# A change to a kernel

A Trainium2 kernel in raw Bass. Each change is traced through the code before it is run; then its result is given, and at the end why.

## The inputs

From the reference program:

~~~python
D_MODEL = 1024
BATCH = 1
SEQ = 512
DEPTH = 1
D_MIX = D_MODEL
D_POOL = D_MIX // 2
POOL_WINDOWS = (2, 4, 8, 16)
N_POOL_GROUPS = len(POOL_WINDOWS)
POOL_GROUP = D_POOL // N_POOL_GROUPS
D_SSM = D_MIX - D_POOL
SSM_GROUP = 16
N_SSM_GROUPS = D_SSM // SSM_GROUP
SSM_STATE = 64
N_DIR = 2
DT_MIN = 0.001
DT_MAX = 0.1
N_EXPERT_GROUPS = 4
EXPERTS_PER_GROUP = 8
TOP_K_IN_GROUP = 2
D_EXPERT = D_MODEL // 4
D_PLE = 256
RMS_EPS = 1e-6
kernel_name = 'hymba_pool_s5_hmoe_block'
F32 = jnp.float32
~~~

The reference program's inputs, by name, type and shape:

~~~text
x: float32 [1, 512, 1024]
p: float32 [1, 1, 512, 256]
g_mix: float32 [1, 1024]
w_in: float32 [1, 1024, 1024]
pool_w: float32 [1, 4, 128, 128]
pool_scale: float32 [1, 512]
ssm_a_re: float32 [1, 2, 32, 64]
ssm_a_im: float32 [1, 2, 32, 64]
ssm_log_dt: float32 [1, 2, 32]
ssm_b_re: float32 [1, 2, 32, 64, 16]
ssm_b_im: float32 [1, 2, 32, 64, 16]
ssm_c_re: float32 [1, 2, 32, 16, 64]
ssm_c_im: float32 [1, 2, 32, 16, 64]
ssm_d: float32 [1, 512]
glu_w: float32 [1, 512, 512]
glu_b: float32 [1, 512]
w_out: float32 [1, 1024, 1024]
g_ffn: float32 [1, 1024]
router_grp_w: float32 [1, 1024, 4]
router_grp_b: float32 [1, 4]
router_exp_w: float32 [1, 4, 1024, 8]
router_exp_b: float32 [1, 4, 8]
exp_w_gate: float32 [1, 4, 8, 1024, 256]
exp_w_up: float32 [1, 4, 8, 1024, 256]
exp_w_down: float32 [1, 4, 8, 256, 1024]
g_ple: float32 [1, 1024]
ple_gate_w: float32 [1, 1024, 1024]
ple_gate_b: float32 [1, 1024]
ple_proj_w: float32 [1, 256, 1024]
g_final: float32 [1024]
~~~

## The kernel

This version passes the check below. Parts that the changes do not touch are left out, as marked.

~~~python
from contextlib import ExitStack
import concourse.bass as bass
import numpy as np
from concourse import mybir
ALU = mybir.AluOpType
ACT = mybir.ActivationFunctionType
AX = mybir.AxisListType
F32 = mybir.dt.float32
I32 = mybir.dt.int32
P = 128
T = 512
DM = 1024
NT = T // P
KC = DM // P
DP = 512
WINDOWS = (2, 4, 8, 16)
PAD = 8
PW_ = T + 2 * PAD
G = 32
CH = 16
NS = 64
L = 8
NCH = T // L
GB = 8
NB = G // GB
# ... lines 26 to 28 left out
DE = 256
DPLE = 256
EPS = 1e-6
CAP = 64
ROUNDS = T // CAP
PIECE = 2048
NPIECE = 18
# ... lines 36 to 59 left out
    half = (np.arange(P) // CAP).astype(np.float32)[:, None]
# ... lines 61 to 63 left out
C_ID, C_TRI, C_ONE, C_EDGE, C_NUM, C_LOW, C_PAIR, C_HALF, C_PLACE, C_END = (
    0, 128, 256, 384, 448, 480, 488, 496, 497, 625)
def at(t, parts, off, dims):
    p0, p1 = parts
    width = t.shape[1]
    return bass.AP(t, p0 * width + off, [[width, p1 - p0]] + [list(d) for d in dims])
def dr(a, off, dims):
    return bass.AP(a.tensor, off, [list(d) for d in dims])
def least(eng, sem, value):
    if isinstance(value, int) and value <= 0:
        return
    eng.wait_ge(sem, value)
class Chain:
    def __init__(self, eng, sem):
        self.eng, self.sem, self.n = eng, sem, 0
    def do(self, ins):
        ins.then_inc(self.sem, 1)
        self.n += 1
        return self.n
    def settle(self):
        self.eng.wait_ge(self.sem, self.n)
def build(nc, A, out):
    ctx = ExitStack()
    with ctx:
        def sb(name, width, dt=F32):
            return ctx.enter_context(nc.sbuf_tensor(name, [P, width], dt))
        def sem(name):
            return ctx.enter_context(nc.semaphore(name))
        def scratch(name, shape, dt=F32):
            return nc.dram_tensor(name, shape, dt, kind="Internal").ap()
        ALL = (0, P)
        FWD, BWD = (0, NS), (NS, P)
        ring = sb("ring", 12 * PIECE)
        h = sb("h", NT * DM)
        big = sb("big", KC * DM)
        ut = sb("ut", KC * T)
        moe = sb("moe", 6144)
        zbuf = sb("zbuf", NB * T + 4 * PW_)
        cst = sb("cst", C_END)
        rw = sb("rw", KC * (NG + NE))
        vec = sb("vec", 24 + 12)
        small = sb("small", 64 + 8 * G)
# ... lines 106 to 116 left out
        vrow = sb("vrow", P)
        bank = [ctx.enter_context(nc.psum_tensor(f"bank{k}", [P, 512], F32)) for k in range(8)]
        V_MIX, V_FFN, V_PLE, V_POOL, V_D, V_GLU = 0, 8, 16, 24, 28, 32
        S_SS, S_RS, S_EPS, S_W1, S_W2, S_SS2, S_RS2, S_SS3, S_RS3, S_SS4, S_RS4, S_WARM = (
            0, 4, 8, 12, 16, 20, 24, 28, 32, 36, 40, 44)
        S_A2, S_T1, S_T2 = 64, 64 + 4 * G, 64 + 6 * G
        R_CW, R_CWN = 0, 4608
        R_U = 9216
        R_BB, R_BBI = R_U + 2048, R_U + 2048 + 528
        R_CL = R_BB + 1056
        R_W = R_CL + 1024
# ... lines 128 to 144 stand in the diff
        XG = ((moe, M_XG), (moe, M_XG + DM), (ut, 2 * DM), (ut, 3 * DM))
        Z_SSM, Z_POOL = 0, NB * T
        Q = {}
        q = 0
        for name, n in (("gm", NT), ("d4", NT * 4), ("e4", NT * 4), ("gs", NT), ("gp", NT),
# ... lines 150 to 154 left out
                        ("pa", 2 * NT * 32), ("pb", 2 * NT * 32), ("r1", NT), ("r2", NT), ("e1", NT), ("e2", NT), ("mx", 1)):
            Q[name] = q
# ... lines 157 to 163 stand in the diff
        pairs_d = scratch("pairs_d", [4 * T, DM // 2])
        ld_c, ld_small, ld_vec, ld_win0, ld_win1, ld_b, ld_craw, ld_poolw = (
            sem(n) for n in ("ld_c", "ld_small", "ld_vec", "ld_win0", "ld_win1", "ld_b", "ld_craw", "ld_poolw"))
        ld_x = [sem(f"ld_x{t}") for t in range(NT)]
        ld_wout0, ld_wout1, ld_glu, ld_ppw, ld_wple, ld_fin = (
            sem(n) for n in ("ld_wout0", "ld_wout1", "ld_glu", "ld_ppw", "ld_wple", "ld_fin"))
        gu_ready = [sem(f"gu_ready{k}") for k in range(NPIECE // 3)]
        down_ready = [sem(f"down_ready{k}") for k in range(NPIECE // 3)]
        dve_step, pool_step = sem("dve_step"), sem("pool_step")
# ... lines 173 to 193 stand in the diff
        d4_done, df_done, ex_done, mask_done, rank_ps, place_done, tbl_ps, slot_done, tbl_filled, tbl_set, idx_done = (
            sem(n) for n in ("d4_done", "df_done", "ex_done", "mask_done", "rank_ps", "place_done", "tbl_ps", "slot_done",
# ... lines 196 to 205 left out
        comb, r_done, gate_ps, gate_in, gate_sb, gated, fin_done = (
            sem(n) for n in ("comb", "r_done", "gate_ps", "gate_in", "gate_sb", "gated", "fin_done"))
        stored = sem("stored")
        ident = at(cst, ALL, C_ID, [[1, P]])
# ... lines 210 to 219 stand in the diff
        def place(p):
# ... lines 221 to 223 left out
        E_WPLE, E_PPW, E_PIN, E_PPT = 6 * PIECE, 10 * PIECE, 11 * PIECE, 11 * PIECE + NT * DPLE
# ... lines 225 to 232 left out
        def vcol(c):
            return at(vec, ALL, c, [[1, 1]])
# ... lines 235 to 242 left out
        def weights(eng, p):
            slot = p % NPIECE // 3
            load_piece(eng, p // 3, p % 3, place(p), gu_ready[slot] if p % 3 < 2 else down_ready[slot])
        @block.sync
        def _(sp):
# ... lines 248 to 276 stand in the diff
            sp.dma_start(at(moe, ALL, M_PW, [[P, 4], [1, P]]),
                         dr(A["pool_w"], 0, [[P, P], [P * P, 4], [1, P]])).then_inc(ld_poolw, 16)
# ... lines 279 to 288 left out
            for m in range(NB):
                sp.wait_ge(zs_done, m + 1)
                for g in range(GB):
                    sp.dma_start(dr(z_d, (m * GB + g) * NCH, [[G * NCH, CH], [CH * G * NCH, L], [1, NCH]]),
                                 at(zbuf, (CH * g, CH * g + CH), Z_SSM + m * T, [[NCH, L], [1, NCH]])
                                 ).then_inc(zs_stored, 16)
# ... lines 295 to 334 stand in the diff
                weights(sp, p)
# ... lines 336 to 383 left out
        def _(act):
            def copy(o, i, signal):
# ... lines 386 to 398 stand in the diff
                act.wait_ge(ss_done, t + 1)
                act.activation(at(small, ALL, S_RS + t, [[1, 1]]), at(small, ALL, S_SS + t, [[1, 1]]), ACT.Sqrt,
                               bias=at(small, ALL, S_EPS, [[1, 1]]), scale=1.0 / DM).then_inc(rms_root, 1)
            act.wait_ge(ld_small, 64)
            act.activation(at(ring, (0, G), R_LAM + 2 * P + 2, [[1, 2]]), at(ring, (0, G), R_LAM + 2 * P, [[1, 2]]),
# ... lines 404 to 419 stand in the diff
                     at(bank[m % 2], ALL, 0, [[L, NCH], [1, L]]), zs_done)
# ... lines 421 to 432 left out
            def wt_out(b):
                for hb in range(2):
# ... lines 435 to 437 left out
                    for ri in range(2):
                        copy(at(moe, ALL, M_WT + (b % 2) * 2048 + ri * 1024 + hb * 512, [[1, 512]]),
# ... lines 440 to 520 stand in the diff
                act.activation(at(moe, (0, CAP), M_SG, [[1, DE]]), at(bank[1 + e % 2], (0, CAP), 0, [[1, DE]]),
                               ACT.Silu).then_inc(sg_sb, 1)
# ... lines 523 to 576 left out
        def _(dve):
            own = Chain(dve, dve_step)
            def tt(o, a, b, op):
                return dve.tensor_tensor(o, a, b, op)
            def seq(ins):
                own.do(ins)
                own.settle()
# ... lines 584 to 606 left out
            seq(dve.scalar_tensor_tensor(lam(5), lam(6), -TP2, lam(5), ALU.mult, ALU.add))
# ... lines 608 to 614 stand in the diff
            seq(tt(lam(10), are, are, ALU.mult))
# ... lines 616 to 631 left out
            seq(tt(lam(6), lam(6), lam(7), ALU.subtract))
# ... lines 633 to 640 stand in the diff
                by = lo + n - 1
# ... lines 642 to 661 left out
            own.do(dve.tensor_copy(at(small, ALL, S_A2 + 2 * G, [[1, G]]), grid(pi + 8 * G, [[1, G]])))
# ... lines 663 to 679 stand in the diff
                    if b:
                        dve.wait_ge(wt_ps, 2 * b + hb - 1)
                    g0 = b * GB + hb * 4
                    gsc = [[P, 4], [CH, L], [1, CH]]
# ... lines 684 to 695 left out
                    own.settle()
# ... lines 697 to 710 stand in the diff
                tt(t2, a_im2, grid(prev, [[G, 2], [1, G]]), ALU.mult).then_inc(scan_a, 1)
                dve.wait_ge(scan_a, n * 3 + 1)
                tt(grid(new, [[1, 2 * G]]), grid(new, [[1, 2 * G]]), at(lanes, ALL, PS_T1, [[1, 2 * G]]),
                   ALU.add).then_inc(scan_a, 1)
                dve.wait_ge(scan_a, n * 3 + 3)
# ... lines 716 to 736 stand in the diff
                   at(ring, ALL, R_YC + m * T, [[NCH, L], [1, NCH]]), ALU.mult).then_inc(cat_done, 1)
# ... lines 738 to 950 left out
        def _(pool):
            own = Chain(pool, pool_step)
            def seq(ins):
                own.do(ins)
                own.settle()
# ... lines 956 to 960 left out
            for off in (0, PAD + T):
# ... lines 962 to 967 stand in the diff
                own.settle()
                seq(pool.tensor_copy(at(ring, FWD, pc, [[1, 9 * G]]), at(ring, FWD, pw, [[1, 9 * G]])))
# ... lines 970 to 996 stand in the diff
                while n < w:
                    width = PW_ - 2 * n + 1
                    dst = M_PT + k * PW_
# ... lines 1000 to 1008 left out
                                              ALU.mult))
# ... lines 1010 to 1016 stand in the diff
                pool.tensor_tensor(hv, hv, at(moe, ALL, M_PT + (n % 2) * 512, [[1, 512]]), ALU.add
# ... lines 1018 to 1091 left out
        def _(pe):
            def mm(o, a, b, start, stop, loose=False):
                return pe.matmul(o, a, b, start=start, stop=stop, skip_group_check=loose)
# ... lines 1095 to 1103 stand in the diff
                pe.wait_ge(xn_done, t + 1)
                for j in range(KC):
                    last = pe.transpose(bank[j][:, t * P:(t + 1) * P], at(moe, ALL, M_XN + t * DM + j * P, [[1, P]]),
# ... lines 1107 to 1111 left out
            pe.wait_ge(lam_done, 1)
            for k, src in enumerate((12, 13, 14, 15)):
# ... lines 1114 to 1120 stand in the diff
            pe.transpose(bank[6][:, 0:12], at(vrow, (0, 12), 0, [[1, P]]), at(cst, (0, 12), C_ID, [[1, 12]])
                         ).then_inc(c_ps, 1)
# ... lines 1123 to 1135 stand in the diff
                least(pe, e_done, 4 * b)
                for ri in range(2):
                    for g in range(GB):
                        last = mm(bank[B_E + ri][:, g * NCH:(g + 1) * NCH],
                                  at(moe, ALL, M_WT + (b % 2) * 2048 + ri * 1024 + g * P, [[1, P]]),
                                  rv(R_U + (b * GB + g) * NCH, NCH), True, True)
                last.then_inc(e_ps, 1)
            def w_rows(b):
                for hb in range(2):
                    pe.wait_ge(w_built, 2 * b + hb + 1)
                    least(pe, wt_done, 2 * (2 * b + hb))
                    for ri in range(2):
                        for g in range(4 * hb, 4 * hb + 4):
                            last = pe.transpose(bank[B_WT + ri][:, (g % 4) * P:(g % 4 + 1) * P],
# ... lines 1150 to 1190 stand in the diff
                for c in chunks:
                    if n == 0 and c >= 4:
                        pe.wait_ge(cat_done, c - 3)
                    last = mm(bank[dst][:, :], at(ut, ALL, c * T + t * P, [[1, P]]),
                              at(big, ALL, c * DM + half * 512, [[1, 512]]), c == chunks[0], c == chunks[-1])
                return last
            def wout0(n):
                least(pe, wo0_sb, n - 2)
# ... lines 1199 to 1241 stand in the diff
                for j in range(KC):
                    last = pe.transpose(bank[2 * t + j // 4][:, (j % 4) * P:(j % 4 + 1) * P],
# ... lines 1244 to 1394 left out
~~~

## The check

Each version is built for the chip and then run in the instruction-level simulator with its race detector on. The run must end, and the outputs must be finite and agree with the reference within bounds. A version can fail by a data race, a semaphore race, a deadlock, NaN or inf, wrong values, a read of memory that it has not written, or a refusal by the build. The simulator fills memory that was never written with NaN and refuses most reads of bytes that still belong to an earlier tile.

## Change 1, to the kernel above

~~~diff
--- before.py
+++ after.py
@@ -128,17 +128,19 @@
         R_T = R_W + 2048
         R_X = R_T + 4096
         R_CRAW = R_CW
+        R_K = R_W
         R_PW = R_T
         R_PC = R_PW + 18 * G
-        R_COEF = R_PC + 18 * G
-        R_TMP = R_COEF + 2 * G
+        R_CS, R_CD = R_PC + 27 * G, R_PC + 27 * G + 512
+        R_TMP = R_CD + 512
         R_GLU = R_T
         R_Y = R_U
         R_YC = R_X
         R_ZG = R_X + 2048
         R_LAM = R_X
         R_BRAW = R_X + 2560
-        assert R_TMP + 2 * 1152 <= R_X and R_X + 65 * 64 <= 12 * PIECE
+        assert R_TMP + 1152 <= R_X and R_X + 65 * 64 <= 12 * PIECE
+        B_KB, KB = 0, 48
         M_WT, M_XO, M_XN = 0, 0, 0
         M_PT, M_PW = 4096, 4096 + 2 * PW_
         M_XT, M_HG, M_SG, M_HT, M_XG = 0, 2048, 2176, 2432, 4096
@@ -157,7 +159,6 @@
             q += n
         assert q <= 4096
         z_d = scratch("z_d", [P, G * NCH])
-        y_d = scratch("y_d", [P, G * NCH])
         k_d = scratch("k_d", [G * CH, 15 * CH])
         v_d = scratch("v_d", [T, DM])
         tbl_d = scratch("tbl_d", [T * NE, 1], I32)
@@ -173,21 +174,21 @@
         ss_done, rms_root, rstd_done, turned_ps, ut_done = (
             sem(n) for n in ("ss_done", "rms_root", "rstd_done", "turned_ps", "ut_done"))
         xn_done, vec_done = sem("xn_done"), sem("vec_done")
-        c_ps, c_done, lam_dt, lam_arg, lam_exp, lam_red, lam_sin, lam_done, lam_ps, lam_lane = (
+        c_ps, c_done, lam_dt, lam_arg, lam_exp, lam_red, lam_sin, lam_done, lam_ps = (
             sem(n) for n in ("c_ps", "c_done", "lam_dt", "lam_arg", "lam_exp", "lam_red", "lam_sin",
-                             "lam_done", "lam_ps", "lam_lane"))
+                             "lam_done", "lam_ps"))
+        ld_gain, kb_done = sem("ld_gain"), sem("kb_done")
         pow_done, pin_done = sem("pow_done"), sem("pin_done")
         win_ps, zs_done, zs_stored = sem("win_ps"), sem("zs_done"), sem("zs_stored")
         u_ready = [sem(f"u_ready{m}") for m in range(NB)]
-        yc_ready = [sem(f"yc_ready{m}") for m in range(NB)]
         w_built, wt_ps, wt_done, e_ps, e_done = (
             sem(n) for n in ("w_built", "wt_ps", "wt_done", "e_ps", "e_done"))
         cw_built, k_ps, k_done, k_stored, toep_ready, tu_done = (
             sem(n) for n in ("cw_built", "k_ps", "k_done", "k_stored", "toep_ready", "tu_done"))
         zp_ps, zp_done, diff_done, a_ps, a_done, wo0_ps, wo0_sb, wo0_done = (
             sem(n) for n in ("zp_ps", "zp_done", "diff_done", "a_ps", "a_done", "wo0_ps", "wo0_sb", "wo0_done"))
-        scan_a, scan_b, xo_re, xo_im, y_ps, y_sb, y_stored = (
-            sem(n) for n in ("scan_a", "scan_b", "xo_re", "xo_im", "y_ps", "y_sb", "y_stored"))
+        scan_a, scan_b, xo_fwd, xo_bwd, y_ps, y_even, y_odd, yt_ps = (
+            sem(n) for n in ("scan_a", "scan_b", "xo_fwd", "xo_bwd", "y_ps", "y_even", "y_odd", "yt_ps"))
         yd_done, zg_done, glu_ps, gate_done, cat_done, wo1_ps, h_done = (
             sem(n) for n in ("yd_done", "zg_done", "glu_ps", "gate_done", "cat_done", "wo1_ps", "h_done"))
         v_done, v_stored, log_ps, logit_sb = sem("v_done"), sem("v_stored"), sem("log_ps"), sem("logit_sb")
@@ -210,10 +211,14 @@
         ident32 = at(cst, (0, 32), C_ID, [[1, 32]])
         B_PIN, B_TMP, B_WT, B_E = 2, 3, 4, 6
         PS_A2, PS_T1, PS_T2 = 0, 4 * G, 6 * G
-        K_FWD, K_BWD, K_MID = 0, 1, 2
+        K_BANK = (4, 5, 6, 7, 2, 0)
         Y_BANK, A_BANK = (0, 1, 2, 4), (5, 6, 7)
-        def k_place(hh, dst):
-            return (4 + 2 * hh, 0) if dst == K_FWD else (5 + 2 * hh, 0) if dst == K_BWD else (4 + 2 * hh, 448)
+        YT_BANK, G_BANK = (3, 0, 5, 1), (2, 4, 7, 6)
+        XO_CUT = (0, 12, 24, 36, 48, 58, NCH)
+        ZP_ORDER, M_ORDER = (3, 2, 1, 0), (0, 2, 1, 3)
+        def y_split(b):
+            return (at(ring, ALL, R_Y + b // 2 * 2 * T + b % 2 * 4 * CH, [[CH, 4], [P, L], [1, CH]]),
+                    at(bank[Y_BANK[b]], ALL, 0, [[P, 4], [CH, L], [1, CH]]))
         PP_BANK = (0, 2, 6, 7)
         ROOT3 = tuple(NT + t + 1 for t in range(NT))
         ROOT4 = tuple(2 * NT + t + 1 for t in range(NT))
@@ -248,29 +253,24 @@
             sp.dma_start(cst[:, :], A["consts"]).then_inc(ld_c, 16)
             for t in range(NT):
                 sp.dma_start(at(h, ALL, t * DM, [[1, DM]]), x_d[t * P:(t + 1) * P, :]).then_inc(ld_x[t], 16)
-            for n, name in enumerate(("ssm_a_re", "ssm_a_im")):
-                sp.dma_start(at(ring, (0, G), R_LAM + n * P, [[NS, 2], [1, NS]]),
-                             dr(A[name], 0, [[NS, G], [G * NS, 2], [1, NS]])).then_inc(ld_small, 16)
-            for d in range(2):
-                sp.dma_start(at(ring, (0, G), R_LAM + 2 * P + d, [[1, 1]]),
-                             dr(A["ssm_log_dt"], d * G, [[1, G], [1, 1]])).then_inc(ld_small, 16)
             sp.dma_start(at(big, ALL, 0, [[DP, KC], [1, DP]]),
                          dr(A["w_in"], DP, [[KC * DM, P], [DM, KC], [1, DP]])).then_inc(ld_win0, 16)
-            for n, name in enumerate(("g_mix", "g_ffn", "g_ple")):
-                sp.dma_start(at(vec, ALL, 8 * n, [[1, KC]]), dr(A[name], 0, [[KC, P], [1, KC]])).then_inc(ld_vec, 16)
-            for n, name in enumerate(("pool_scale", "ssm_d", "glu_b")):
-                sp.dma_start(at(vrow, (4 * n, 4 * n + 4), 0, [[1, P]]),
-                             dr(A[name], 0, [[P, 4], [1, P]])).then_inc(ld_vec, 16)
+            for n, name in enumerate(("ssm_b_re", "ssm_b_im")):
+                for d in range(2):
+                    sp.dma_start(at(ring, (d * NS, d * NS + NS), R_BRAW + n * G * CH, [[CH, G], [1, CH]]),
+                                 dr(A[name], d * G * NS * CH, [[CH, NS], [NS * CH, G], [1, CH]])
+                                 ).then_inc(ld_b, 16)
             for n, name in enumerate(("ssm_c_re", "ssm_c_im")):
                 for d in range(2):
                     sp.dma_start(at(ring, ALL, R_CRAW + n * 4 * P + d * NS, [[P, NB], [1, NS]]),
                                  dr(A[name], d * G * CH * NS, [[NS, P], [GB * CH * NS, NB], [1, NS]])
                                  ).then_inc(ld_craw, 16)
-            for n, name in enumerate(("ssm_b_re", "ssm_b_im")):
-                for d in range(2):
-                    sp.dma_start(at(ring, (d * NS, d * NS + NS), R_BRAW + n * G * CH, [[CH, G], [1, CH]]),
-                                 dr(A[name], d * G * NS * CH, [[CH, NS], [NS * CH, G], [1, CH]])
-                                 ).then_inc(ld_b, 16)
+            for n, name in enumerate(("pool_scale", "ssm_d", "glu_b")):
+                sp.dma_start(at(vrow, (4 * n, 4 * n + 4), 0, [[1, P]]),
+                             dr(A[name], 0, [[P, 4], [1, P]])).then_inc(ld_vec, 16)
+            for n, name in enumerate(("g_ffn", "g_ple")):
+                sp.dma_start(at(vec, ALL, 8 + 8 * n, [[1, KC]]), dr(A[name], 0, [[KC, P], [1, KC]])
+                             ).then_inc(ld_vec, 16)
             sp.dma_start(at(big, ALL, KC * DP, [[DP, KC], [1, DP]]),
                          dr(A["w_in"], 0, [[KC * DM, P], [DM, KC], [1, DP]])).then_inc(ld_win1, 16)
             sp.wait_ge(turned_ps, 1)
@@ -295,40 +295,34 @@
                 sp.wait_ge(zs_stored, 16 * GB * (m + 1))
                 sp.dma_start(at(ring, ALL, R_U + m * T, [[1, T]]),
                              dr(z_d, m * T, [[G * NCH, P], [1, T]])).then_inc(u_ready[m], 16)
-            sp.wait_ge(win_ps, NB)
+            sp.wait_ge(zp_ps, NB)
+            sp.dma_start(at(big, ALL, 4 * DM, [[DM, 4], [1, DM]]),
+                         dr(A["w_out"], 4 * P * DM, [[DM, P], [P * DM, 4], [1, DM]])).then_inc(ld_wout1, 16)
+            sp.wait_ge(k_ps, 6)
             sp.dma_start(at(big, ALL, 0, [[DM, 4], [1, DM]]),
                          dr(A["w_out"], 0, [[DM, P], [P * DM, 4], [1, DM]])).then_inc(ld_wout0, 16)
+            sp.wait_ge(k_done, 6)
             for hh in range(2):
-                sp.wait_ge(k_done, 3 * (hh + 1))
-                for q in range(4):
-                    sp.dma_start(dr(k_d, (hh * 16 + q) * CH * 15 * CH,
-                                    [[15 * CH, CH], [4 * CH * 15 * CH, 4], [1, 15 * CH]]),
-                                 at(ring, (32 * q, 32 * q + CH), R_W + hh * 960, [[240, 4], [1, 240]])
+                for row, slot, lag, n in ((0, 1, 8, 7), (CH, 2, 0, 7), (2 * CH, 0, 7, 1)):
+                    p0 = hh * NS + row
+                    sp.dma_start(dr(k_d, hh * 16 * CH * 15 * CH + lag * CH,
+                                    [[15 * CH, CH], [CH * 15 * CH, 16], [1, n * CH]]),
+                                 at(ring, (p0, p0 + CH), R_K + slot * CH, [[9 * CH, 16], [1, n * CH]])
                                  ).then_inc(k_stored, 16)
-            sp.wait_ge(k_stored, 16 * 8)
+            sp.wait_ge(k_stored, 16 * 6)
             sp.wait_ge(cw_built, NB)
             for s in range(L):
                 sp.dma_start(at(ring, (CH * s, CH * s + CH), R_T, [[P, G], [1, P]]),
                              dr(k_d, (L - 1 - s) * CH, [[15 * CH, CH], [CH * 15 * CH, G], [1, P]])
                              ).then_inc(toep_ready, 16)
-            sp.wait_ge(zp_ps, NB)
-            sp.dma_start(at(big, ALL, 4 * DM, [[DM, 4], [1, DM]]),
-                         dr(A["w_out"], 4 * P * DM, [[DM, P], [P * DM, 4], [1, DM]])).then_inc(ld_wout1, 16)
             sp.wait_ge(tu_done, 1)
             sp.dma_start(at(ring, ALL, R_GLU, [[DP, 4], [1, DP]]),
                          dr(A["glu_w"], 0, [[DP, P], [P * DP, 4], [1, DP]])).then_inc(ld_glu, 16)
-            sp.wait_ge(xo_re, 4)
-            sp.wait_ge(xo_im, 4)
-            for m in range(NB):
-                sp.wait_ge(y_sb, m + 1)
-                sp.dma_start(dr(y_d, m * T, [[G * NCH, P], [1, T]]),
-                             at(ring, ALL, R_Y + m * T, [[1, T]])).then_inc(y_stored, 16)
-                sp.wait_ge(y_stored, 16 * (m + 1))
-                for g in range(GB):
-                    sp.dma_start(at(ring, (CH * g, CH * g + CH), R_YC + m * T, [[NCH, L], [1, NCH]]),
-                                 dr(y_d, (m * GB + g) * NCH, [[G * NCH, CH], [CH * G * NCH, L], [1, NCH]])
-                                 ).then_inc(yc_ready[m], 16)
-            for p in range(6):
+            sp.wait_ge(y_ps, NB)
+            for p in range(4):
+                weights(sp, p)
+            sp.wait_ge(yt_ps, NB)
+            for p in range(4, 6):
                 weights(sp, p)
             sp.wait_ge(cat_done, NB)
             for p in range(6, 12):
@@ -386,13 +380,20 @@
                 act.activation(o, i, ACT.Copy).then_inc(signal, 1)
             def mean_root(src, junk, ss, t, done):
                 act.activation(junk, src, ACT.Square, accum_out=at(small, ALL, ss + t, [[1, 1]])).then_inc(done, 1)
-            def warm(k):
-                act.activation(at(small, ALL, S_WARM + k, [[1, 1]]), at(small, ALL, S_EPS, [[1, 1]]), ACT.Sqrt)
+            def warm(k, function=ACT.Sqrt):
+                act.activation(at(small, ALL, S_WARM + k, [[1, 1]]), at(small, ALL, S_EPS, [[1, 1]]), function)
             def take(j, gain):
                 act.activation(at(ut, ALL, j * T, [[1, T]]), bank[j][:, :], ACT.Copy, scale=vcol(gain + j)
                                ).then_inc(ut_done, 1)
+            act.dma_start(at(vec, ALL, V_MIX, [[1, KC]]), dr(A["g_mix"], 0, [[KC, P], [1, KC]])).then_inc(ld_gain, 16)
+            for n, name in enumerate(("ssm_a_re", "ssm_a_im")):
+                act.dma_start(at(ring, (0, G), R_LAM + n * P, [[NS, 2], [1, NS]]),
+                              dr(A[name], 0, [[NS, G], [G * NS, 2], [1, NS]])).then_inc(ld_small, 16)
+            for d in range(2):
+                act.dma_start(at(ring, (0, G), R_LAM + 2 * P + d, [[1, 1]]),
+                              dr(A["ssm_log_dt"], d * G, [[1, G], [1, 1]])).then_inc(ld_small, 16)
             act.wait_ge(eps_set, 1)
-            warm(0)
+            warm(0, ACT.Sqrt)
             for t in range(NT):
                 act.wait_ge(ld_x[t], 16)
                 mean_root(at(h, ALL, t * DM, [[1, DM]]), at(moe, ALL, M_XN + t * DM, [[1, DM]]), S_SS, t, ss_done)
@@ -404,16 +405,14 @@
                            ACT.Exp).then_inc(lam_dt, 1)
             act.wait_ge(lam_arg, 1)
             act.activation(lam(4), lam(3), ACT.Exp).then_inc(lam_exp, 1)
-            act.wait_ge(turned_ps, 1)
-            act.wait_ge(ld_vec, 96)
-            for j in range(0, KC, 2):
-                take(j, V_MIX)
+            warm(1, ACT.Sin)
             act.wait_ge(lam_red, 1)
             act.activation(lam(8), lam(7), ACT.Sin).then_inc(lam_sin, 1)
             act.activation(lam(9), lam(7), ACT.Sin, scale=0.5).then_inc(lam_sin, 1)
-            act.wait_ge(lam_ps, 1)
-            copy(at(ring, ALL, R_PW + G, [[9 * G, 2], [1, G]]), at(bank[7], ALL, 0, [[G, 2], [1, G]]), lam_lane)
-            copy(at(ring, ALL, R_COEF, [[1, 2 * G]]), bank[7][:, 64:128], lam_lane)
+            act.wait_ge(turned_ps, 1)
+            act.wait_ge(ld_gain, 16)
+            for j in range(0, KC, 2):
+                take(j, V_MIX)
             def zs_out(m):
                 act.wait_ge(win_ps, m + 1)
                 copy(at(zbuf, ALL, Z_SSM + m * T, [[1, NCH], [NCH, L]]),
@@ -440,81 +439,91 @@
                              bank[B_WT + ri][:, :], wt_done)
             def e_out(b):
                 act.wait_ge(e_ps, b + 1)
-                for ri in range(2):
-                    src = bank[B_E + ri]
-                    copy(at(ring, FWD, R_X + 64 + ri * G + b * GB, [[1, GB], [64, NCH]]),
-                         at(src, FWD, 0, [[NCH, GB], [1, NCH]]), e_done)
-                    copy(at(ring, BWD, R_X + 64 * NCH + ri * G + b * GB, [[1, GB], [-64, NCH]]),
-                         at(src, BWD, 0, [[NCH, GB], [1, NCH]]), e_done)
-            def zp_out(m):
-                act.wait_ge(zp_ps, m + 1)
-                copy(at(zbuf, ALL, Z_POOL + m * PW_ + PAD, [[1, T]]), bank[m % 2][:, :], zp_done)
+                src = bank[B_E]
+                copy(at(ring, FWD, R_X + 64 + b * GB, [[1, GB], [64, NCH]]),
+                     at(src, FWD, 0, [[NCH, GB], [1, NCH]]), e_done)
+                copy(at(ring, BWD, R_X + 64 * NCH + b * GB, [[1, GB], [-64, NCH]]),
+                     at(src, BWD, 0, [[NCH, GB], [1, NCH]]), e_done)
+            def zp_out(i):
+                act.wait_ge(zp_ps, i + 1)
+                copy(at(zbuf, ALL, Z_POOL + ZP_ORDER[i] * PW_ + PAD, [[1, T]]), bank[i % 2][:, :], zp_done)
+            def xo_out(c):
+                a, b = XO_CUT[c:c + 2]
+                act.wait_ge(scan_b, b - 2)
+                copy(at(moe, FWD, M_XO + a, [[NCH, 2 * G], [1, b - a]]),
+                     at(ring, FWD, R_X + 64 * a, [[1, 2 * G], [64, b - a]]), xo_fwd)
+                if b < NCH:
+                    copy(at(moe, BWD, M_XO + NCH - b, [[NCH, 2 * G], [1, b - a]]),
+                         at(ring, BWD, R_X + 64 * (b - 1), [[1, 2 * G], [-64, b - a]]), xo_bwd)
             zs_out(1)
+            zs_out(2)
             wt_out(0)
-            zs_out(2)
+            zs_out(3)
             wt_out(1)
-            zs_out(3)
             e_out(0)
+            zp_out(0)
             wt_out(2)
-            zp_out(0)
             e_out(1)
             wt_out(3)
+            e_out(2)
+            e_out(3)
             zp_out(1)
-            e_out(2)
             zp_out(2)
-            e_out(3)
+            xo_out(0)
             zp_out(3)
             act.wait_ge(wt_ps, 2 * NB)
-            for hh in range(2):
-                act.wait_ge(k_ps, hh + 1)
-                for dst, off, n in ((K_BWD, 0, 112), (K_MID, 112, 16), (K_FWD, 128, 112)):
-                    src, col = k_place(hh, dst)
-                    copy(at(ring, ALL, R_W + hh * 960 + off, [[240, 4], [1, n]]),
-                         at(bank[src], ALL, col, [[n, 4], [1, n]]), k_done)
-            for m in range(4):
-                act.wait_ge(a_ps, m + 1)
-                act.activation(at(ut, ALL, m * T, [[1, T]]), bank[A_BANK[m % 3]][:, :], ACT.Copy, scale=vcol(V_POOL + m)
+            for k in range(6):
+                n = 3 * 9 * CH if k < 5 else 9 * CH
+                act.wait_ge(k_ps, k + 1)
+                copy(at(ring, ALL, R_K + k * 27 * CH, [[1, n]]), bank[K_BANK[k]][:, 0:n], k_done)
+            xo_out(1)
+            warm(2, ACT.Gelu_apprx_tanh)
+            for i, m in enumerate(ZP_ORDER):
+                act.wait_ge(a_ps, i + 1)
+                act.activation(at(ut, ALL, m * T, [[1, T]]), bank[A_BANK[i % 3]][:, :], ACT.Copy, scale=vcol(V_POOL + m)
                                ).then_inc(a_done, 1)
             def wo0_out(n):
                 act.wait_ge(wo0_ps, n + 1)
                 least(act, wo0_done, n - 1)
                 copy(at(moe, ALL, M_PT + (n % 2) * 512, [[1, 512]]), bank[A_BANK[n % 3]][:, :], wo0_sb)
+            xo_out(2)
             for n in range(4):
                 wo0_out(n)
-            act.wait_ge(scan_b, NCH - 1)
-            for gh in range(2):
-                copy(at(moe, FWD, M_XO + gh * 16 * NCH, [[NCH, 16], [1, NCH]]),
-                     at(ring, FWD, R_X + gh * 16, [[1, 16], [64, NCH]]), xo_re)
-                copy(at(moe, BWD, M_XO + gh * 16 * NCH, [[NCH, 16], [1, NCH]]),
-                     at(ring, BWD, R_X + 64 * (NCH - 1) + gh * 16, [[1, 16], [-64, NCH]]), xo_re)
+            xo_out(3)
             wo0_out(4)
             wo0_out(5)
-            act.wait_ge(tu_done, 1)
-            for b in range(NB):
+            xo_out(4)
+            wo0_out(6)
+            xo_out(5)
+            for b in (0, 2):
                 act.wait_ge(y_ps, b + 1)
-                copy(at(ring, ALL, R_Y + b * T, [[1, T]]), bank[Y_BANK[b]][:, :], y_sb)
-            for m in range(NB):
-                act.wait_ge(yd_done, m + 1)
+                copy(*y_split(b), y_even)
+            for i, m in enumerate(M_ORDER):
+                act.wait_ge(yd_done, i + 1)
                 act.activation(at(ring, ALL, R_ZG + m * T, [[1, T]]), at(ring, ALL, R_YC + m * T, [[1, T]]),
                                ACT.Gelu_apprx_tanh).then_inc(zg_done, 1)
-                if m >= 2:
-                    wo0_out(m + 4)
+                if i == 1:
+                    wo0_out(7)
+            warm(3, ACT.Sigmoid)
             for m in range(NB):
                 act.wait_ge(glu_ps, m + 1)
-                act.activation(at(ring, ALL, R_YC + m * T, [[1, T]]), bank[m][:, :], ACT.Sigmoid,
+                act.activation(at(ring, ALL, R_YC + m * T, [[1, T]]), bank[G_BANK[m]][:, :], ACT.Sigmoid,
                                bias=vcol(V_GLU + m)).then_inc(gate_done, 1)
+            warm(4, ACT.Sqrt)
             for t in range(NT):
                 act.wait_ge(h_done, 2 * (t + 1))
                 mean_root(at(h, ALL, t * DM, [[1, DM]]), at(zbuf, ALL, t * DM, [[1, DM]]), S_SS2, t, ss_done)
                 act.wait_ge(ss_done, NT + t + 1)
                 act.activation(at(small, ALL, S_RS2 + t, [[1, 1]]), at(small, ALL, S_SS2 + t, [[1, 1]]), ACT.Sqrt,
                                bias=at(small, ALL, S_EPS, [[1, 1]]), scale=1.0 / DM).then_inc(rms_root, 1)
+            warm(5, ACT.Exp)
             act.wait_ge(d4_done, 1)
             act.activation(at(ut, ALL, Q["e4"], [[1, NT * 4]]), at(ut, ALL, Q["d4"], [[1, NT * 4]]), ACT.Exp
                            ).then_inc(ex_done, 1)
             act.wait_ge(df_done, 1)
             act.activation(at(ut, ALL, Q["ex"], [[1, NT]]), at(ut, ALL, Q["df"], [[1, NT]]), ACT.Exp
                            ).then_inc(ex_done, 1)
+            warm(6, ACT.Silu)
             def silu(e):
                 act.wait_ge(gu_ps, e + 1)
                 least(act, hg_sb, 2 * e)
@@ -608,7 +617,7 @@
             seq(dve.scalar_tensor_tensor(lam(5), lam(6), -TP3, lam(5), ALU.mult, ALU.add))
             dve.tensor_scalar(lam(7), lam(5), PI_LO, -PI_LO, ALU.min, ALU.max).then_inc(lam_red, 1)
             dve.wait_ge(turned_ps, 1)
-            dve.wait_ge(ld_vec, 96)
+            dve.wait_ge(ld_gain, 16)
             for j in range(1, KC, 2):
                 dve.tensor_scalar(at(ut, ALL, j * T, [[1, T]]), bank[j][:, :], vcol(V_MIX + j), None, ALU.mult
                                   ).then_inc(ut_done, 1)
@@ -633,8 +642,9 @@
             tt(lam(15), lam(6), lam(10), ALU.mult).then_inc(lam_done, 1)
             def grid(off, dims):
                 return at(ring, ALL, off, dims)
-            dve.wait_ge(lam_lane, 2)
+            dve.wait_ge(lam_ps, 1)
             pr, pi = R_PW, R_PW + 9 * G
+            own.do(dve.tensor_copy(grid(R_PW + G, [[9 * G, 2], [1, G]]), at(bank[7], ALL, 0, [[G, 2], [1, G]])))
             own.do(dve.memset(grid(pr, [[1, G]]), 1.0))
             own.do(dve.memset(grid(pi, [[1, G]]), 0.0))
             for lo, n in ((1, 1), (1, 2), (1, 4)):
@@ -663,17 +673,24 @@
             own.do(dve.tensor_scalar(at(small, ALL, S_A2 + 3 * G, [[1, G]]), grid(pi + 8 * G, [[1, G]]), -1.0, None, ALU.mult))
             dve.wait_ge(ld_b, 64)
             gc = [[CH, G], [1, CH]]
-            cr, ci = grid(R_COEF, [[1, G], [0, CH]]), grid(R_COEF + G, [[1, G], [0, CH]])
+            cr, ci = at(bank[7], ALL, 2 * G, [[1, G], [0, CH]]), at(bank[7], ALL, 3 * G, [[1, G], [0, CH]])
             br, bi = grid(R_BRAW, gc), grid(R_BRAW + 512, gc)
-            own.do(dve.memset(grid(R_BB + 512, [[1, 16]]), 0.0))
-            own.do(dve.memset(grid(R_BBI + 512, [[1, 16]]), 0.0))
+            tmp = at(bank[B_TMP], ALL, 0, gc)
             own.do(tt(grid(R_BB, gc), cr, br, ALU.mult))
-            own.do(tt(grid(R_TMP, gc), ci, bi, ALU.mult))
+            own.do(tt(tmp, ci, bi, ALU.mult))
+            own.settle()
+            own.do(tt(grid(R_BB, gc), grid(R_BB, gc), tmp, ALU.subtract))
             own.do(tt(grid(R_BBI, gc), cr, bi, ALU.mult))
-            own.do(tt(grid(R_TMP + 512, gc), ci, br, ALU.mult))
             own.settle()
-            own.do(tt(grid(R_BB, gc), grid(R_BB, gc), grid(R_TMP, gc), ALU.subtract))
-            own.do(tt(grid(R_BBI, gc), grid(R_BBI, gc), grid(R_TMP + 512, gc), ALU.add))
+            seq(tt(tmp, ci, br, ALU.mult))
+            own.do(tt(grid(R_BBI, gc), grid(R_BBI, gc), tmp, ALU.add))
+            def e_out(b):
+                dve.wait_ge(e_ps, b + 1)
+                src = bank[B_E + 1]
+                dve.tensor_copy(at(ring, FWD, R_X + 64 + G + b * GB, [[1, GB], [64, NCH]]),
+                                at(src, FWD, 0, [[NCH, GB], [1, NCH]])).then_inc(e_done, 1)
+                dve.tensor_copy(at(ring, BWD, R_X + 64 * NCH + G + b * GB, [[1, GB], [-64, NCH]]),
+                                at(src, BWD, 0, [[NCH, GB], [1, NCH]])).then_inc(e_done, 1)
             dve.wait_ge(pin_done, 4)
             for b in range(NB):
                 for hb in range(2):
@@ -697,14 +714,27 @@
                     seq(tt(tmp, pw_i, b_r, ALU.mult))
                     tt(w_i, w_i, tmp, ALU.add).then_inc(w_built, 1)
                     dve.wait_ge(w_built, 2 * b + hb + 1)
+                if b == NB - 2:
+                    e_out(0)
             dve.memset(grid(R_X, [[1, 64]]), 0.0).then_inc(x_zero, 1)
             seq(dve.tensor_copy(at(bank[B_TMP], ALL, PS_A2, [[1, 4 * G]]), at(small, ALL, S_A2, [[1, 4 * G]])))
+            dve.wait_ge(win_ps, NB)
+            kb = [[KB * G, 2], [KB, G], [1, CH]]
+            bb = [[R_BBI - R_BB, 2], [CH, G], [1, CH]]
+            own.do(dve.memset(at(big, FWD, B_KB + CH, kb), 0.0))
+            own.do(dve.memset(at(big, BWD, B_KB, kb), 0.0))
+            e_out(1)
+            own.do(dve.tensor_copy(at(big, FWD, B_KB, kb), at(ring, FWD, R_BB, bb)))
+            own.do(dve.tensor_copy(at(big, BWD, B_KB + CH, kb), at(ring, BWD, R_BB, bb)))
+            e_out(2)
+            dve.tensor_copy(at(big, ALL, B_KB + 2 * CH, kb), grid(R_BB, bb)).then_inc(kb_done, 1)
+            e_out(3)
+            own.settle()
             dve.wait_ge(x_zero, 1)
             dve.wait_ge(e_done, 16)
             lanes = bank[B_TMP]
             a_re2, a_im2 = at(lanes, ALL, PS_A2, [[G, 2], [1, G]]), at(lanes, ALL, PS_A2 + 2 * G, [[G, 2], [1, G]])
             t1, t2 = at(lanes, ALL, PS_T1, [[G, 2], [1, G]]), at(lanes, ALL, PS_T2, [[G, 2], [1, G]])
-            UNROLL = 9
             def scan_step(n):
                 prev, new = R_X + n * 64 + 64, R_X + n * 64 + 128
                 tt(t1, a_re2, grid(prev, [[G, 2], [1, G]]), ALU.mult).then_inc(scan_a, 1)
@@ -716,21 +746,18 @@
                 tt(grid(new, [[G, 2], [1, G]]), grid(new, [[G, 2], [1, G]]),
                    at(lanes, ALL, PS_T2 + G, [[-G, 2], [1, G]]), ALU.add).then_inc(scan_b, 1)
                 dve.wait_ge(scan_b, n + 1)
-            assert (NCH - 1) % UNROLL == 0
-            with dve.Fori(0, (NCH - 1) // UNROLL) as i:
-                for u in range(UNROLL):
-                    scan_step(i * UNROLL + u)
-            for gh in range(2):
-                dve.tensor_copy(at(moe, FWD, M_XO + 2048 + gh * 16 * NCH, [[NCH, 16], [1, NCH]]),
-                                at(ring, FWD, R_X + G + gh * 16, [[1, 16], [64, NCH]])).then_inc(xo_im, 1)
-                dve.tensor_copy(at(moe, BWD, M_XO + 2048 + gh * 16 * NCH, [[NCH, 16], [1, NCH]]),
-                                at(ring, BWD, R_X + 64 * (NCH - 1) + G + gh * 16, [[1, 16], [-64, NCH]])
-                                ).then_inc(xo_im, 1)
-            for m in range(NB):
-                dve.wait_ge(yc_ready[m], 16 * GB)
-                yc = at(ring, ALL, R_YC + m * T, [[1, T]])
-                dve.scalar_tensor_tensor(yc, at(zbuf, ALL, Z_SSM + m * T, [[1, T]]), vcol(V_D + m), yc,
-                                         ALU.mult, ALU.add).then_inc(yd_done, 1)
+            for n in range(NCH - 2):
+                scan_step(n)
+            a, b = XO_CUT[-2:]
+            dve.tensor_copy(at(moe, BWD, M_XO + NCH - b, [[NCH, 2 * G], [1, b - a]]),
+                            at(ring, BWD, R_X + 64 * (b - 1), [[1, 2 * G], [-64, b - a]])).then_inc(xo_bwd, 1)
+            for b in (1, 3):
+                dve.wait_ge(y_ps, b + 1)
+                dve.tensor_copy(*y_split(b)).then_inc(y_odd, 1)
+            for i, m in enumerate(M_ORDER):
+                dve.wait_ge(yt_ps, i + 1)
+                dve.scalar_tensor_tensor(at(ring, ALL, R_YC + m * T, [[1, T]]), at(zbuf, ALL, Z_SSM + m * T, [[1, T]]),
+                                         vcol(V_D + m), bank[YT_BANK[m]][:, :], ALU.mult, ALU.add).then_inc(yd_done, 1)
             for m in range(NB):
                 dve.wait_ge(gate_done, m + 1)
                 tt(at(ut, ALL, (4 + m) * T, [[1, L], [L, NCH]]), at(ring, ALL, R_ZG + m * T, [[NCH, L], [1, NCH]]),
@@ -962,6 +989,10 @@
                 own.do(pool.memset(at(zbuf, ALL, Z_POOL + off, [[PW_, 4], [1, PAD]]), 0.0))
             def grid(off, dims):
                 return at(ring, ALL, off, dims)
+            pool.wait_ge(c_done, 2)
+            cl, cn = grid(R_CL, [[1, 512]]), grid(R_CL + 512, [[1, 512]])
+            own.do(pool.tensor_tensor(grid(R_CS, [[1, 512]]), cn, cl, ALU.add))
+            own.do(pool.tensor_tensor(grid(R_CD, [[1, 512]]), cn, cl, ALU.subtract))
             pool.wait_ge(pow_done, 1)
             for ri in range(2):
                 pw, pc = R_PW + ri * 9 * G, R_PC + ri * 9 * G
@@ -970,27 +1001,26 @@
                 seq(pool.tensor_copy(at(ring, BWD, pc, [[1, G]]), at(ring, BWD, pw, [[1, G]])))
                 seq(pool.tensor_copy(at(ring, BWD, pc + G, [[G, 8], [1, G]]),
                                         at(ring, BWD, pw + 8 * G, [[-G, 8], [1, G]])))
-            pool.wait_ge(c_done, 2)
+            seq(pool.tensor_tensor(grid(R_PC + 18 * G, [[1, 9 * G]]), grid(R_PC, [[1, 9 * G]]),
+                                   grid(R_PC + 9 * G, [[1, 9 * G]]), ALU.add))
             for b in range(NB):
                 g0 = b * GB
                 gsc = [[9 * CH, GB], [CH, 9], [1, CH]]
-                pw_r = grid(R_PC + g0, [[1, GB], [G, 9], [0, CH]])
-                pw_i = grid(R_PC + 9 * G + g0, [[1, GB], [G, 9], [0, CH]])
-                c_r = grid(R_CL + g0 * CH, [[CH, GB], [0, 9], [1, CH]])
-                c_n = grid(R_CL + 512 + g0 * CH, [[CH, GB], [0, 9], [1, CH]])
+                pw_r, pw_i, pw_s = (grid(R_PC + k * 9 * G + g0, [[1, GB], [G, 9], [0, CH]]) for k in range(3))
+                c_r, c_s, c_d = (grid(k + g0 * CH, [[CH, GB], [0, 9], [1, CH]]) for k in (R_CL, R_CS, R_CD))
                 o_r, o_n = grid(R_CW + g0 * 9 * CH, gsc), grid(R_CWN + g0 * 9 * CH, gsc)
-                tmp = grid(R_TMP + 1152, gsc)
+                tmp = grid(R_TMP, gsc)
                 own.settle()
-                own.do(pool.tensor_tensor(o_r, pw_r, c_r, ALU.mult))
-                own.do(pool.tensor_tensor(tmp, pw_i, c_n, ALU.mult))
-                own.do(pool.tensor_tensor(o_n, pw_r, c_n, ALU.mult))
+                own.do(pool.tensor_tensor(tmp, pw_s, c_r, ALU.mult))
+                own.do(pool.tensor_tensor(o_r, pw_i, c_d, ALU.mult))
+                own.do(pool.tensor_tensor(o_n, pw_r, c_s, ALU.mult))
                 own.settle()
-                seq(pool.tensor_tensor(o_r, o_r, tmp, ALU.add))
-                seq(pool.tensor_tensor(tmp, pw_i, c_r, ALU.mult))
+                seq(pool.tensor_tensor(o_r, tmp, o_r, ALU.add))
                 pool.tensor_tensor(o_n, o_n, tmp, ALU.subtract).then_inc(cw_built, 1)
                 pool.wait_ge(cw_built, b + 1)
-            for i, w in enumerate(WINDOWS):
-                pool.wait_ge(zp_done, i + 1)
+            for step, i in enumerate(ZP_ORDER):
+                w = WINDOWS[i]
+                pool.wait_ge(zp_done, step + 1)
                 z = Z_POOL + i * PW_
                 src, base, n, k = zbuf, z, 1, 0
                 own.settle()
@@ -1010,7 +1040,7 @@
                 own.settle()
                 zi = at(zbuf, ALL, z + PAD, [[1, T]])
                 pool.tensor_tensor(zi, at(moe, ALL, mean, [[1, T]]), zi, ALU.subtract).then_inc(diff_done, 1)
-                pool.wait_ge(diff_done, i + 1)
+                pool.wait_ge(diff_done, step + 1)
             for n in range(2 * NT):
                 pool.wait_ge(wo0_sb, n + 1)
                 hv = at(h, ALL, n * 512, [[1, 512]])
@@ -1095,9 +1125,10 @@
             def rv(off, n, parts=ALL):
                 return at(ring, parts, off, [[1, n]])
             def win(m, dst, col):
-                for j in range(KC):
+                order = (1, 3, 5, 7, 0, 2, 4, 6)
+                for j in order:
                     last = mm(bank[dst][:, :], at(big, ALL, col + j * DP + m * P, [[1, P]]),
-                              at(ut, ALL, j * T, [[1, T]]), j == 0, j == KC - 1)
+                              at(ut, ALL, j * T, [[1, T]]), j == order[0], j == order[-1])
                 return last
             pe.wait_ge(ld_c, 16)
             for t in range(NT):
@@ -1114,7 +1145,7 @@
                 last = pe.transpose(bank[7][:, k * G:(k + 1) * G], lam(src), ident32)
             last.then_inc(lam_ps, 1)
             pe.wait_ge(ld_craw, 64)
-            pe.wait_ge(ld_vec, 96)
+            pe.wait_ge(ld_vec, 80)
             for ri in range(2):
                 for m in range(NB):
                     pe.transpose(bank[4 + ri][:, m * P:(m + 1) * P], rv(R_CRAW + ri * 512 + m * P, P), ident)
@@ -1123,13 +1154,13 @@
             def z_ssm(m):
                 least(pe, zs_done, m - 1)
                 win(m, m % 2, 0).then_inc(win_ps, 1)
-            def z_pool(m):
+            def z_pool(i):
                 pe.wait_ge(ld_win1, 16)
-                if m < 2:
-                    pe.wait_ge(zs_done, m + 3)
+                if i < 2:
+                    pe.wait_ge(zs_done, i + 3)
                 else:
-                    pe.wait_ge(zp_done, m - 1)
-                win(m, m % 2, KC * DP).then_inc(zp_ps, 1)
+                    pe.wait_ge(zp_done, i - 1)
+                win(ZP_ORDER[i], i % 2, KC * DP).then_inc(zp_ps, 1)
             def end_states(b):
                 pe.wait_ge(wt_done, 4 * (b + 1))
                 pe.wait_ge(u_ready[b], 16)
@@ -1150,41 +1181,42 @@
                                                 rv(R_W + ri * 1024 + g * P, P), ident)
                     last.then_inc(wt_ps, 1)
             z_ssm(1)
+            z_ssm(2)
             pe.wait_ge(c_done, 2)
             pe.wait_ge(vec_done, 1)
-            pe.wait_ge(lam_lane, 2)
             w_rows(0)
-            z_ssm(2)
+            z_ssm(3)
             w_rows(1)
-            z_ssm(3)
             end_states(0)
+            z_pool(0)
             w_rows(2)
-            z_pool(0)
             end_states(1)
             w_rows(3)
+            end_states(2)
+            end_states(3)
             z_pool(1)
-            end_states(2)
             z_pool(2)
-            end_states(3)
             z_pool(3)
             pe.wait_ge(wt_done, 4 * NB)
             pe.wait_ge(e_done, 4 * NB)
             pe.wait_ge(cw_built, NB)
-            for hh in range(2):
-                for i in range(4):
-                    for q in range(4):
-                        g = hh * 16 + 4 * i + q
-                        rows = slice(32 * q, 32 * q + 32)
-                        for dst, parts, slot, n in ((K_FWD, FWD, 1, 112), (K_BWD, BWD, 2, 112), (K_MID, ALL, 0, 16)):
-                            to, col = k_place(hh, dst)
-                            for k, (b_off, c_off) in enumerate(((R_BB, R_CW), (R_BBI, R_CWN))):
-                                last = mm(bank[to][rows, col + i * n:col + (i + 1) * n], rv(b_off + g * CH, 32, parts),
-                                          rv(c_off + g * 9 * CH + slot * CH, n, parts), k == 0, k == 1)
-                last.then_inc(k_ps, 1)
-            def pool_out(m):
-                pe.wait_ge(diff_done, m + 1)
-                least(pe, a_done, m - 2)
-                mm(bank[A_BANK[m % 3]][:, :], at(moe, ALL, M_PW + m * P, [[1, P]]),
+            pe.wait_ge(kb_done, 1)
+            pe.wait_ge(zp_done, 3)
+            for pos in range(16):
+                dst, col = bank[K_BANK[pos // 3]], pos % 3 * 9 * CH
+                for hh in range(2):
+                    g = hh * 16 + pos
+                    for k, c_off in enumerate((R_CW, R_CWN)):
+                        last = mm(dst[hh * NS:(hh + 1) * NS, col:col + 9 * CH],
+                                  at(big, ALL, B_KB + (k * G + g) * KB, [[1, NS]]),
+                                  rv(c_off + g * 9 * CH, 9 * CH), k == 0, k == 1)
+                if pos % 3 == 2 or pos == 15:
+                    last.then_inc(k_ps, 1)
+            def pool_out(i):
+                m = ZP_ORDER[i]
+                pe.wait_ge(diff_done, i + 1)
+                least(pe, a_done, i - 2)
+                mm(bank[A_BANK[i % 3]][:, :], at(moe, ALL, M_PW + m * P, [[1, P]]),
                    at(zbuf, ALL, Z_POOL + m * PW_ + PAD, [[1, T]]), True, True).then_inc(a_ps, 1)
             def wout(n, dst, chunks):
                 t, half = n // 2, n % 2
@@ -1199,43 +1231,63 @@
                 wout(n, A_BANK[n % 3], range(4)).then_inc(wo0_ps, 1)
             pe.wait_ge(ld_poolw, 16 * 8)
             pe.wait_ge(k_done, 6)
-            for m in range(4):
-                pool_out(m)
+            for i in range(4):
+                pool_out(i)
             pe.wait_ge(ld_wout0, 16)
             pe.wait_ge(a_done, 4)
-            for n in range(3):
+            for n in range(4):
                 wout0(n)
             pe.wait_ge(toep_ready, 16 * L)
             pe.wait_ge(zp_done, 4)
+            def chunk_rows(b, hh):
+                return bank[Y_BANK[b]][hh * NS:(hh + 1) * NS, :]
             for b in range(NB):
-                for g in range(GB):
-                    gg = b * GB + g
-                    last = mm(bank[Y_BANK[b]][:, g * NCH:(g + 1) * NCH], rv(R_T + gg * P, P), rv(R_U + gg * NCH, NCH),
-                              g == 0, False, True)
+                for k in range(4):
+                    for hh in range(2):
+                        g = 16 * hh + 4 * b + k
+                        last = mm(chunk_rows(b, hh)[:, k * P:(k + 1) * P], rv(R_U + g * NCH, NCH), rv(R_T + g * P, P),
+                                  k == 0, False, True)
             last.then_inc(tu_done, 1)
-            for n in range(3, 6):
+            for n in range(4, 7):
                 wout0(n)
+            def y_rows(b):
+                for k in range(4):
+                    for ri, c_off in enumerate((R_CW, R_CWN)):
+                        for hh in range(2):
+                            g = 16 * hh + 4 * b + k
+                            last = mm(chunk_rows(b, hh)[:, k * P:(k + 1) * P],
+                                      at(moe, ALL, M_XO + ri * 2048 + g * NCH, [[1, NCH]]),
+                                      rv(c_off + g * 9 * CH + CH, P), False, k == 3 and ri == 1, True)
+                last.then_inc(y_ps, 1)
+            def y_turned(m):
+                hh, half = m // 2, m % 2
+                pe.wait_ge(y_even, half + 1)
+                pe.wait_ge(y_odd, half + 1)
+                parts = (hh * NS, (hh + 1) * NS)
+                for s in range(L):
+                    last = pe.transpose(bank[YT_BANK[m]][:, s * NCH:(s + 1) * NCH],
+                                        at(ring, parts, R_Y + half * 2 * T + s * P, [[1, P]]),
+                                        at(cst, parts, C_ID + hh * NS, [[1, NS]]))
+                last.then_inc(yt_ps, 1)
+            pe.wait_ge(xo_fwd, len(XO_CUT) - 1)
+            pe.wait_ge(xo_bwd, len(XO_CUT) - 1)
             for b in range(NB):
-                pe.wait_ge(xo_re, 2 * (b // 2 + 1))
-                pe.wait_ge(xo_im, 2 * (b // 2 + 1))
-                for g in range(GB):
-                    gg = b * GB + g
-                    for ri, c_off in enumerate((R_CW, R_CWN)):
-                        last = mm(bank[Y_BANK[b]][:, g * NCH:(g + 1) * NCH], rv(c_off + gg * 9 * CH + CH, P),
-                                  at(moe, ALL, M_XO + ri * 2048 + gg * NCH, [[1, NCH]]), False,
-                                  g == GB - 1 and ri == 1, True)
-                last.then_inc(y_ps, 1)
+                y_rows(b)
+            pe.wait_ge(wo0_sb, 7)
+            y_turned(0)
+            y_turned(2)
+            wout0(7)
+            y_turned(1)
+            y_turned(3)
             pe.wait_ge(ld_glu, 16)
-            pe.wait_ge(y_sb, NB)
-            for c, n in enumerate((None, None, 6, 7)):
-                if n:
-                    wout0(n)
-                pe.wait_ge(zg_done, c + 1)
-                for m in range(NB):
-                    last = mm(bank[m][:, :], rv(R_GLU + c * DP + m * P, P), rv(R_ZG + c * T, T),
-                              c == 0, c == NB - 1)
-                    if c == NB - 1:
-                        last.then_inc(glu_ps, 1)
+            pe.wait_ge(wo0_sb, 8)
+            for m in range(NB):
+                for i, c in enumerate(M_ORDER):
+                    if m == 0:
+                        pe.wait_ge(zg_done, i + 1)
+                    last = mm(bank[G_BANK[m]][:, :], rv(R_GLU + c * DP + m * P, P), rv(R_ZG + c * T, T),
+                              i == 0, i == NB - 1)
+                last.then_inc(glu_ps, 1)
             pe.wait_ge(ld_wout1, 16)
             def turned(src, base, ready, t):
                 pe.wait_ge(ready, t + 1)
~~~

### Trace

1. Hunks in order.
   - Layout: R_K, R_CS, R_CD, R_TMP, B_KB.
   - y_d and lam_lane go; ld_gain, kb_done, xo_fwd, xo_bwd, y_even, y_odd and yt_ps come.
   - Bank maps: K_BANK, YT_BANK, G_BANK.
   - SP: load order, `k_d` stores, y_d round trip removed, weights split.
   - ACT: small loads, warm-ups, half of e_out, xo_out pieces, y copies.
   - DVE: coefficients from bank 7, kb build, e_out halves, 62 unrolled scan steps.
   - Pool: three-product complex form, reversed window order.
   - PE: 64-row kernel products, swapped Y operands, transposes, GLU banks.

2. Addresses. R_W = 13344, R_T = R_PW = 15392, R_PC = 15968, R_CS = 16832, R_CD = 17344, R_TMP = 17856, ending at 19008, below R_X = 19488. R_K spans 5*432+144 = 2304 columns, 13344 to 15648, so it covers 256 columns of R_PW. ACT writes R_K after `k_ps`, which PE reaches after `wt_done` 16 and `cw_built` 4. DVE and Pool have then read the powers. The Toeplitz loads overwrite that tail only after `k_stored` 96, which is 6 DMAs of 16. Closed.

3. Loads. `ld_vec` now has 3+2 = 5 DMAs, and PE waits 80. ld_gain is one DMA, waited at 16 by ACT and DVE. ld_small still totals 64. The later g_ffn readers sit behind PE's wait through its increments. S_WARM+6 = 50 is below 64.

4. Do DVE reads of bank 7 (`cr`, `ci`) race with PE? DVE waits `lam_ps`. PE next writes bank 7 in end_states(0), behind `wt_done` 4, hence behind w_built, which follows the BB arithmetic. Each product has one PSUM input. The shared `tmp` in bank 3 is rewritten only after a settle that covers its reader. The copy into R_PW+G is `own.do`, and the settle before the first power product lies in left-out lines.

5. Pool algebra: (pr+pi)cr + pi(cn-cr) = pr·cr + pi·cn, and pr(cn+cr) - (pr+pi)cr = pr·cn - pi·cr. Both equal the old results. `tmp` is settled before use, and `cw_built` closes each trip. The windows wait `step + 1`, matching zp_out and pool_out, which use ZP_ORDER[i]; weights, gains and ut slot go by m.

6. Does splitting e_out deadlock? DVE's e_out(0) follows the b=2 build, whose last wait is wt_ps 4. PE reaches end_states(0) after w_rows(1), so it arrives. end_states(1) needs e_done 4, two from ACT and two from DVE. e_out(1) on DVE follows b=3, which needs wt_ps 6, from w_rows(2), placed before end_states(1). end_states(2) and (3) need 8 and 12. No later e_out can supply those counts early. Closed.

7. kb: DVE waits win_ps 4, then writes big 0..3072. The last lhsT is (32+31)*48+64 = 3088, so 16 columns of old w_in, which are written and finite; they feed only rows 48..63, which are never stored. Rows 0..15 are FWD only, 16..31 BWD only, 32..47 both. Slots 1..7 are forward powers 1..7, to lags 8..14; slots 2..8 are backward powers 7..1, to lags 0..6; slot 0 goes to lag 7. All correct. `kb_done` rides the last copy while the earlier ones are only `own.do`. The Trainium skill states the Vector queue is strict FIFO, with each operation waiting for the previous pipeline to empty, so completion of the last covers them. SP overwrites big's low half only after k_ps 6.

8. K banks 4,5,6,7,2,0. Banks 4/5 are free by wt_done 16 and 6/7 by e_done 16; bank 2's powers have been consumed; bank 0 last held pool step 2, covered by `zp_done` 3. ACT reads one bank while PE fills another. Three complete groups share a bank sequentially, so a later start cannot harm an unfinished sum.

9. Scan: step n writes state n+2. xo_out(0) needs states 0..11, the last from n=9, so scan_b 10 = b-2. A middle trip with b=36 needs 34. The end b=64 needs 62, the total number of steps. Backward destination NCH-b+i reads state b-1-i, that is 63-c. The xo_fwd count is 6; xo_bwd is 5 on ACT plus 1 on DVE. M_XO overlaps M_WT, but the scan follows e_done 16.

10. Y: lhsT is U (64 chunk columns), rhs is T (128), output 64 partitions at 0 or 64. For k==0 each hh clears its own two quadrants; for k>0 the bits are clear and the write overwrites. The Trainium skill gives this bank by quadrant rule. y_rows then accumulates. y_split puts group 4*(b%2)+k at column s*128+16*that. A transpose with a 64 by 64 identity at matching partitions gives 128 by 64, at s*64, the layout of zbuf. R_Y overlays R_U, whose readers are finished.

11. Bank reuse: turned m=0 uses bank 3 after the scan; m=2 uses 5 after wo0_sb 7 (n=6 was there); m=1 and 3 use 0 and 1 after the second y_even and y_odd, hence after the first. yt_ps order 0,2,1,3 matches M_ORDER on DVE and ACT. wo0_out(7) waits for PE work after y_turned(2) and for wo0_done 6, Pool's additions behind wo0_sb 6, so it arrives. GLU banks 2 and 4 are copied out; 7 and 6 are covered by `wo0_sb` 8. Weights 0..3 follow y_ps 4, and 4..5 follow yt_ps 4, when R_Y is read; `place` is left out.

12. After GLU, does the second w_out half collide? The n=0 product begins at `cat_done` 1, which implies only gate 0 has been read. Its bank is in a left-out line. If it were 4, 6 or 7 it would meet an unread gate; with another bank it is safe, and for n≥1 all gates are done. Nothing printed settles this.

13. Nothing printed fails. The riskiest new access is the pieced read of R_X during the scan, closed by `act.wait_ge(scan_b, b - 2)`. The remaining danger is a bank race at the left-out w_out destination. The forecast is a pass with that reserve.

Verdict before the run: it passes the check (chance of passing: 71 in 100).

### Result

The version passed the check. It also gave the right result on a Trainium2 chip.

## Why change 1 passed

A near version deadlocked:

~~~text
DeadlockException: Deadlock detected!
simulate(): machine quiescent with 30 timeline(s) still parked — deadlock:
  core 0 I-147: parked on SemWait { wait: SyncWait { sync_type: semaphore, id: 169, ant_name: Some("tu_done"), wait_mode: sem_ge_imm, wait_value: Some(1), wait_reg: None }, receive_overhead_ns: 0 }
  core 0 I-1583: parked on SemWait { wait: SyncWait { sync_type: semaphore, id: 182, ant_name: Some("y_ps"), wait_mode: sem_ge_imm, wait_value: Some(2), wait_reg: None }, receive_overhead_ns: 7 }
[cut]
~~~

From that version to this one:

~~~diff
--- before.py
+++ after.py
@@ -1019,7 +1019,7 @@
                 pool.tensor_tensor(o_n, o_n, tmp, ALU.subtract).then_inc(cw_built, 1)
                 pool.wait_ge(cw_built, b + 1)
-            for n, i in enumerate(ZP_ORDER):
+            for step, i in enumerate(ZP_ORDER):
                 w = WINDOWS[i]
-                pool.wait_ge(zp_done, n + 1)
+                pool.wait_ge(zp_done, step + 1)
                 z = Z_POOL + i * PW_
                 src, base, n, k = zbuf, z, 1, 0
@@ -1041,5 +1041,5 @@
                 zi = at(zbuf, ALL, z + PAD, [[1, T]])
                 pool.tensor_tensor(zi, at(moe, ALL, mean, [[1, T]]), zi, ALU.subtract).then_inc(diff_done, 1)
-                pool.wait_ge(diff_done, n + 1)
+                pool.wait_ge(diff_done, step + 1)
             for n in range(2 * NT):
                 pool.wait_ge(wo0_sb, n + 1)
~~~

The easiest place to break was the counter of Pool's reversed window loop. The body contains `src, base, n, k = zbuf, z, 1, 0` and `while n < w:`, so `n` is at least `w` when that loop ends. The passing version counts trips with `step`, which no printed body line reassigns, and its closing wait `pool.wait_ge(diff_done, step + 1)` asks for 1, 2, 3, 4.

The near version counted with `n`. Its top wait was still correct. The closing one was not: ZP_ORDER starts at 3, so w = 16 and the wait asked for at least 17. `diff_done` stood at 1, and the loop can raise it to only 4. Pool stopped there.

PE then blocks in `pool_out(1)` at `pe.wait_ge(diff_done, i + 1)`, which needs 2, before it issues the products behind `tu_done` and `y_ps`. That matches the message: I-147 is likely SP's `sp.wait_ge(tu_done, 1)`, and I-1583 likely DVE's `dve.wait_ge(y_ps, b + 1)` at b = 1. Both are victims; the printed part does not show Pool's wait. The kernel before the change used `i + 1`, with no printed reassignment of `i`. The deciding rule comes from the code: a semaphore wait above every increment it can receive never ends.

The trace in hindsight. The forecast was right. Step 5 touched the deciding place, "The windows wait `step + 1`", but it did not note that the body reuses `n`, so the near fault was not closed on paper. Step 7 takes completion of the last copy as covering the earlier ones; that rests on the strict FIFO queue and PE's wait on `kb_done`, not on the drain, which the Trainium skill's VectorE page calls no data-visibility fence. The simulator pass and the right chip result show no harm in those runs, not a guarantee. Step 12's doubt about the second w_out half's bank rested on a left-out line; the pass shows the checker found no conflict there. Step 4's settle, step 11's `place` and step 12's bank were left out, which kept confidence moderate.

To carry over. When a loop's order changes and its wait target moves to a new Python counter, check whether the body reassigns that name before the later wait, and compare the first trip's target with the increments that can exist.
